# A change to a kernel

A Trainium2 kernel in raw Bass. Each change is traced through the code before it is run; then its result is given, and at the end why.

## The inputs

From the reference program:

~~~python
D_MODEL = 1024
BATCH = 1
SEQ = 512
DEPTH = 2
DEC_BATCH = 8
DEC_SEQ = 8
PAST_LEN = 2048
PAGE_SIZE = 128
N_A = DEPTH // 2
N_B = DEPTH - N_A
MEM_W = D_MODEL // 4
H_MEM = 4
MEM_HD = MEM_W // H_MEM
N_MEM = 256
RET_HD = 128
H_RET = (D_MODEL - MEM_W) // RET_HD
RET_W = H_RET * RET_HD
RET_CHUNK = 128
V_HD = 128
H_MLA = (D_MODEL - MEM_W) // V_HD
MLA_W = H_MLA * V_HD
Q_LORA = 384
KV_LORA = 256
NOPE = 128
ROPE = 64
Q_BLOCK = 128
D_FF = 4 * D_MODEL
ROPE_BASE = 10000.0
EPS = 1e-6
kernel_name = 'yoco_retention_mla_memory_decoder_step'
F32 = jnp.float32
~~~

The reference program's inputs, by name, type and shape:

~~~text
x_prompt: float32 [1, 512, 1024]
x_sample: float32 [8, 8, 1024]
mem_prompt: float32 [1, 256, 1024]
state_ret: float32 [1, 8, 6, 128, 128]
cache_mla: float32 [160, 128, 320]
cache_mem_k: float32 [2, 8, 256, 4, 64]
cache_mem_v: float32 [2, 8, 256, 4, 64]
page_table: int32 [8, 16]
a_norm1: float32 [1, 1024]
a_w_in: float32 [1, 1024, 3328]
a_w_out: float32 [1, 1024, 1024]
b_norm1: float32 [1, 1024]
b_w_in: float32 [1, 1024, 640]
b_q_norm: float32 [1, 384]
b_w_qb: float32 [1, 384, 1152]
b_w_out: float32 [1, 1024, 1024]
kv_norm: float32 [1024]
w_dkv: float32 [1024, 320]
kv_a_norm: float32 [256]
w_uk: float32 [6, 256, 128]
w_uv: float32 [6, 256, 128]
mem_norm: float32 [2, 1024]
w_mem_k: float32 [2, 1024, 256]
w_mem_v: float32 [2, 1024, 256]
mlp_norm: float32 [2, 1024]
w_up: float32 [2, 1024, 4096]
w_down: float32 [2, 4096, 1024]
final_norm: float32 [1024]
~~~

## The kernel

This version passes the check below. Parts that the changes do not touch are left out, as marked.

~~~python
from contextlib import ExitStack
import numpy as np
import concourse.bass as bass
from concourse import mybir
F32 = mybir.dt.float32
F32R = mybir.dt.float32r
I32 = mybir.dt.int32
ALU = mybir.AluOpType
ACT = mybir.ActivationFunctionType
AX = mybir.AxisListType.X
P = 128
D = 1024
KD = D // P
SEQ, NB, TS = 512, 8, 8
NS = NB * TS
ROWS = SEQ + NS
HALF = ROWS // 2
RT = SEQ // P
DEPTH = 2
H_MEM, MEM_HD, NMEM, MEM_W = 4, 64, 256, 256
H_RET, RET_W = 6, 768
H_MLA, Q_LORA, KV, NOPE, ROPE = 6, 384, 256, 128, 64
CKR = KV + ROPE
# ... lines 24 to 32 left out
MEM_UNITS = 2 * RT
UNITS = MEM_UNITS + RT * H_MLA
CHUNKS = 16
# ... lines 36 to 42 stand in the diff
NEW = NS
CHUNK = 512
M_MEM = 0
M_Z = M_MEM + 4 * DEPTH
M_OUT = [0, 0]
M_MLP = [0, 0]
M_OUT[0] = M_Z + 2 + 4 * H_RET
# ... lines 50 to 53 left out
M_OUT[1] = M_QB + H_MLA + H_MLA // 2
M_MLP[1] = M_OUT[1] + KD
M_END = M_MLP[1] + 2 * GROUP * NGROUP
NRAW = 4
# ... lines 58 to 62 left out
TILE = ROWS * 4
ACTS = KD * TILE
A_RES = BASE
A_XH = A_RES + ACTS
A_XL = A_XH + ACTS
A_MH = A_XL + ACTS
A_ML = A_MH + ACTS
A_RAW = A_ML + ACTS
A_WH = A_RAW + NRAW * KD * P * 4
A_WL = A_WH + NSPLIT * KD * P * 4
A_KT = A_WL + NSPLIT * KD * P * 4
A_MROW = A_KT + DEPTH * 2 * NMEM * 4
A_IDENT = A_MROW + DEPTH * 2 * 512 * 4
A_ONES = A_IDENT + 512
A_GAIN = A_ONES + 512
A_VEC = A_GAIN + 288
A_RSTD = A_VEC + 256
# ... lines 80 to 88 left out
        self.sem, self.n, self.lap, self.i, self.at = sem, 0, 0, None, 0
# ... lines 90 to 100 left out
def build(nc, t, o):
    with ExitStack() as ctx:
        def sb(name, shape, dtype, where):
            size = int(np.prod(shape[1:])) * 4
            assert where >= BASE and where % 32 == 0 and where + size <= SB_END, (name, where, size)
            return nc.alloc_sbuf_tensor_at(name, shape, dtype, offset=where)
        def sem(name):
            return ctx.enter_context(nc.semaphore(name))
# ... lines 109 to 111 left out
        mh = sb("mh", [P, KD, ROWS], F32R, A_MH)
        ml = sb("ml", [P, KD, ROWS], F32R, A_ML)
# ... lines 114 to 118 left out
        ident = sb("ident", [P, P], F32, A_IDENT)
# ... lines 120 to 164 left out
        memT = sb("memT", [P, KD, NMEM], F32, z0)
        vT = sb("vT", [P, 4, NMEM], F32, z0 + 4 * TILE)
# ... lines 167 to 172 stand in the diff
        newmask = takeB("newmask", [P, PAIRS, NEW])
# ... lines 174 to 177 left out
        qs = takeB("qs", [P, 6, NB, HT])
# ... lines 179 to 183 left out
        for layer in range(DEPTH):
# ... lines 185 to 201 left out
        qa = sb("qa", [P, 3, ROWS], F32, A_XH + 3 * TILE)
# ... lines 203 to 215 stand in the diff
        sO = sb("sO", [P, KV], F32, A_KT + 1024)
        ytmp = sb("ytmp", [P, KD, ROWS], F32, A_XH)
        yrow = [sb(f"yrow{n}", [P, D], F32, A_MH + n * D * 4) for n in range(RT + 1)]
        vec = sb("vec", [P, 64], F32, A_VEC)
        ps = ctx.enter_context(nc.psum_tensor("ps", [P, 8, 512], F32))
# ... lines 221 to 227 left out
        dve_own, act_own, pool_own = sem("dve_own"), sem("act_own"), sem("pool_own")
# ... lines 229 to 236 left out
        out_dma, y_out = sem("out_dma"), sem("y_out")
# ... lines 238 to 243 left out
        ms_sc, ms_max, ms_exp, ms_ptr, ms_pt, ms_pv, ms_o, ms_otr, ms_hi, ms_lo = (
            sem(f"ms_{n}") for n in ("sc", "max", "exp", "ptr", "pt", "pv", "o", "otr", "hi", "lo"))
        s0_in = sem("s0_in")
        s_out = sem("s_out")
        r_rows, r_act, r_dve, r_kv, r_os, r_state, r_o, r_osb = (
            sem(f"r_{n}") for n in ("rows", "act", "dve", "kv", "os", "state", "o", "osb"))
        r_cent, r_sq, r_var, r_std, r_mix, r_hi, r_lo = (
            sem(f"r_{n}") for n in ("cent", "sq", "var", "std", "mix", "hi", "lo"))
# ... lines 252 to 256 left out
        kv_ps, kv_act, kv_dve = sem("kv_ps"), sem("kv_act"), sem("kv_dve")
# ... lines 258 to 267 stand in the diff
        n_out = [0]
# ... lines 269 to 289 stand in the diff
            return w[0:k * P, col:col + P].rearrange("(k p) n -> p k n", p=P)
        @block.sync
        def _(sp):
            def load(m, src, i=None, k=KD):
                if m >= NRAW or i is not None:
                    sp.wait_ge(wlo_ready, at(m - NRAW + 1, i))
                sp.dma_start(raw[:, m % NRAW, 0:k, :], src).then_inc(w_loaded[m % NRAW], 16)
            sp.dma_start(ident[:, :], t["c_ident"]).then_inc(mem_in, 16)
            for n in range(2):
                sp.dma_start(memrow[:, n, :], t["mem_prompt"][0, P * n:P * n + P, :]).then_inc(mem_in, 16)
# ... lines 300 to 309 left out
            def out_and_mlp(layer, w_out):
                for j in range(KD):
                    load(M_OUT[layer] + j, wcols(w_out, P * j))
                m0 = M_MLP[layer]
                up, down = t["w_up"][layer], t["w_down"][layer]
                with sp.Fori(0, NGROUP) as i:
                    for j in range(GROUP):
                        load(m0 + j, up[:, bass.ds(i * (GROUP * P) + j * P, P)].rearrange("(k p) n -> p k n", p=P), i)
                    for j in range(KD):
                        load(m0 + GROUP + j, down[bass.ds(i * (GROUP * P), GROUP * P), P * j:P * j + P].rearrange("(k p) n -> p k n", p=P), i)
# ... lines 320 to 325 left out
            for n in range(2):
                sp.dma_start(raw[:, m % NRAW, :, 64 * n:64 * n + 64], kr_w).then_inc(w_loaded[m % NRAW], 16)
            for j in range(5):
                load(M_BIN + j, wcols(t["b_w_in"][0], P * j))
            sp.wait_ge(acc_ready, M_KV + 3)
            sp.dma_start(table[:, :], t["page_table"].rearrange("(a b) n -> a (b n)", a=1)).then_inc(table_in, 16)
            sp.wait_ge(table_in, 16)
            def load_pages(n):
                for bb in range(2):
# ... lines 335 to 341 stand in the diff
            for h in range(H_MLA):
                load(M_QB + h, wcols(wq, (NOPE + ROPE) * h, 3), k=3)
            for j in range(H_MLA // 2):
                m = M_QB + H_MLA + j
                sp.wait_ge(wlo_ready, m - NRAW + 1)
# ... lines 347 to 350 left out
            sp.wait_ge(acc_ready, M_OUT[1])
            sp.wait_ge(wlo_ready, M_OUT[1])
            for n in range(1, CHUNKS):
# ... lines 354 to 364 stand in the diff
                sp.wait_ge(y_row_act, n + 1)
                dst = o["y_p"][0, P * n:P * n + P, :] if n < RT else o["y_s"].rearrange("b t d -> (b t) d")
                sp.dma_start(dst, yrow[n][0:P if n < RT else NS, :]).then_inc(y_out, 16)
            sp.wait_ge(y_out, 16 * (RT + 1))
        loaded_value = {}
        double = {M_KV + 2} | {M_QB + H_MLA + j for j in range(H_MLA // 2)}
        total = [0] * NRAW
# ... lines 372 to 377 left out
        def _(pool):
# ... lines 379 to 392 left out
                def keys(b):
                    if b >= 4:
                        pool.wait_ge(ms_tr, NB * layer + b - 3)
                    pool.dma_start(m["kc"][:, b % 4], t["cache_mem_k"][layer, b].rearrange("(r p) h d -> p r (h d)", p=P)).then_inc(ms_kc[b % 4], 16)
# ... lines 397 to 429 left out
            pool.wait_ge(s_out, 32 * H_RET)
            pool.wait_ge(r_lo, H_RET)
# ... lines 432 to 435 left out
            pool.wait_ge(c_row, RT + 1)
# ... lines 437 to 462 stand in the diff
            def stats(squares):
# ... lines 464 to 543 left out
            def mem_samples(layer, side):
# ... lines 545 to 588 left out
                def back(G):
                    pe.wait_ge(ms_o, G + 1)
                    for j in range(2):
                        last = pe.transpose(ps[:, bank + 3, P * j:P * j + P], mb["OS"][:, P * j:P * j + P], ident[:, :])
                    last.then_inc(ms_otr, 1)
                G = 2 * layer
# ... lines 595 to 681 left out
            for k in range(2, 12):
# ... lines 683 to 699 stand in the diff
                stats((24, 45)[layer])
                m0, h0 = M_MLP[layer], GROUP * NGROUP * layer
                def group(i, base):
                    for j in range(GROUP):
                        dense(m0 + base + j, tiles(xh), tiles(xl), i=i, k=KD,
                              ready=(x_lo, lambda kk: x0 + kk + 1) if j == 0 else None)
                    for j in range(KD):
                        dense(m0 + base + GROUP + j, tiles(mh), tiles(ml), i=i, k=KD,
# ... lines 708 to 714 stand in the diff
            stats(34)
# ... lines 716 to 723 left out
            def turn(n):
# ... lines 725 to 729 left out
                bank = 4 + n % 2
                if n <= RT:
                    rows = P if n < RT else NS
# ... lines 733 to 745 left out
            def key_or_value(e):
                if e >= 4:
                    pe.wait_ge((kv_act, kv_dve)[e % 2], (e - 4) // 2 + 1)
                for c in range(2):
                    if e < H_MLA:
                        last = mm(ps[:, e % 4, 0:SEQ], uk[:, c, e, :], cT[:, c, 0:SEQ], start=(c == 0), stop=(c == 1))
                    else:
                        r, half = (e - H_MLA) // 2, (e - H_MLA) % 2
# ... lines 754 to 761 left out
            for c in range(2):
                for h in range(H_MLA):
                    last = mm(ps[:, 6 + c, NS * h:NS * h + NS], ukT[:, h, P * c:P * c + P], qn[:, h, SEQ:ROWS], start=True, stop=True)
# ... lines 765 to 773 stand in the diff
                if q < MEM_UNITS:
# ... lines 775 to 784 left out
            def unit_turn(q):
# ... lines 786 to 799 left out
            def unit_values(q):
# ... lines 801 to 812 left out
                else:
                    i, h = (q - MEM_UNITS) // H_MLA, (q - MEM_UNITS) % H_MLA
# ... lines 815 to 920 stand in the diff
                last = mm(ps[0:rows, 7, 64 * r:64 * r + 64], ss[:, P * r:P * r + rows], ones[:, 0:64], start=True, stop=True)
            last.then_inc(ss_ps, 1)
            pe.wait_ge(acc_free, M_END)
            pe.wait_ge(y_ready, KD)
            for n in range(2 * (RT + 1)):
                r, g = n // 2, n % 2
                rows = P if r < RT else NS
                if n >= 7:
                    pe.wait_ge((y_row_dve, y_row_act)[(n - 7) % 2], (n - 7) // 2 + 1)
# ... lines 930 to 933 left out
        def _(act):
            own = Count(act_own)
            def do(ins, count=own):
                ins.then_inc(count.sem, 1)
                count.n += 1
# ... lines 939 to 945 stand in the diff
                if m >= 2 or i is not None:
# ... lines 947 to 1006 left out
            def mem_samples(layer, side):
# ... lines 1008 to 1012 left out
                def turned(G):
                    act.wait_ge(ms_ptr, G + 1)
                    do(f(mb["PTS"][:, :, :], ps[:, 7, 0:256].rearrange("p (r c) -> p r c", r=2), ACT.Copy), C[ms_pt])
# ... lines 1016 to 1023 left out
                G = 2 * layer
# ... lines 1025 to 1131 left out
            def qb_tile(n):
                if M_QB + n + 1 < M_OUT[1]:
                    w_head(M_QB + n + 1)
                if n == 0:
# ... lines 1136 to 1138 left out
                    for c in range(2):
                        act.dma_start(uv[:, c, :, :], t["w_uv"][:, P * c:P * c + P, :].rearrange("h p n -> p h n")).then_inc(uv_in, 16)
            mem_samples(1, qb_tile)
            for e in range(0, ITEMS, 2):
                act.wait_ge(kv_ps, e + 1)
                if e < H_MLA:
                    do(f(kn[:, e, :], ps[:, e % 4, 0:SEQ], ACT.Copy), C[kv_act])
                else:
# ... lines 1147 to 1153 stand in the diff
                    act.wait_ge(u_tr, q - 1)
                v = 16 * (q % 2)
# ... lines 1156 to 1164 left out
            def unit_turn(q):
                if not 0 <= q < UNITS:
                    return
                act.wait_ge(u_tr, q + 1)
                if q >= 2:
                    act.wait_ge(u_pv, q - 1)
                keys = CHUNK if q < MEM_UNITS else P * ((q - MEM_UNITS) // H_MLA + 1)
                do(f(mPT[:, q % 2, 0:keys], ps[:, 2, 0:keys], ACT.Copy), C[u_pt])
            def unit_values(q):
                if not 0 <= q < UNITS or (q < MEM_UNITS and q % 2 == 0):
                    return
                act.wait_ge(u_pv, q + 1)
                if q < MEM_UNITS:
                    i = q // 2
                    do(f(mh[:, 6:8, P * i:P * i + P], ps[:, 3, 0:2 * P].rearrange("p (b r) -> p b r", b=2), ACT.Copy), C[u_hi])
# ... lines 1180 to 1211 stand in the diff
                if s % 5:
# ... lines 1213 to 1245 stand in the diff
            do(f(mh[:, 0:H_MLA, SEQ:ROWS], ps[:, 6, 0:H_MLA * NS].rearrange("p (h r) -> p h r", h=H_MLA), ACT.Copy), C[uv_hi])
# ... lines 1247 to 1250 left out
            act.wait_ge(y_inv, 1)
            for r in range(RT + 1):
                rows = P if r < RT else NS
# ... lines 1254 to 1256 left out
        def _(dve):
            own = Count(dve_own)
            def do(ins, count=own):
                ins.then_inc(count.sem, 1)
                count.n += 1
                dve.wait_ge(count.sem, count.value())
# ... lines 1263 to 1269 stand in the diff
                dve.wait_ge(whi_ready, at(m + 1, i))
# ... lines 1271 to 1351 left out
            def mem_samples(layer, side):
                mb, bank = mem[layer], 4
                def keys(b):
                    dve.wait_ge(ms_tr, NB * layer + b + 1)
                    do(copy(mb["kcT"][:, b % 2], ps[:, bank + b % 2, :].rearrange("p (j m) -> p j m", j=2)), C[ms_kT])
# ... lines 1357 to 1376 left out
                G = 2 * layer
# ... lines 1378 to 1568 left out
            for k in range(ITEMS):
                if k <= RT:
                    rows = P if k < RT else NS
# ... lines 1572 to 1576 left out
                if k % 2:
                    dve.wait_ge(kv_ps, k + 1)
                    if k < H_MLA:
                        do(copy(kn[:, k, :], ps[:, k % 4, 0:SEQ]), C[kv_dve])
# ... lines 1581 to 1587 stand in the diff
                            qr[64 * a:64 * a + 64, :, SEQ:ROWS].rearrange("p j (b t) -> p j b t", t=TS)))
            def latent_queries(half, which, c, count=own):
                rows, src = (slice(0, P), slice(0, P)) if half is None else (slice(64 * half[0], 64 * half[0] + 64), slice(64 * half[1], 64 * half[1] + 64))
                do(copy(qs[rows, which, :, :].rearrange("p b (h t) -> p h b t", t=TS),
                        ps[src, 6 + c, 0:H_MLA * NS].rearrange("p (h b t) -> p h b t", h=H_MLA, t=TS)), count)
            rope_queries(0, 2)
# ... lines 1594 to 1606 stand in the diff
                if q < MEM_UNITS:
                    do(dve.reduce_max(vec[:, v:v + 2], ps[:, q % 2, :].rearrange("p (b m) -> p b m", b=2), AX))
                    do(ts(vec[:, v + 4:v + 6], vec[:, v:v + 2], -MEM_SCALE, None, ALU.mult), C[u_max])
                else:
                    i = (q - MEM_UNITS) // H_MLA
                    last = ps[:, q % 2, P * i:P * i + P]
                    do(tt(last, last, diag[:, :], ALU.add))
                    do(dve.reduce_max(vec[:, v:v + 1], ps[:, q % 2, 0:P * (i + 1)], AX))
                    do(ts(vec[:, v + 4:v + 5], vec[:, v:v + 1], -MLA_SCALE, None, ALU.mult), C[u_max])
            def unit_norm(q):
# ... lines 1617 to 1628 left out
            def unit_values(q):
                if not 0 <= q < UNITS or (q < MEM_UNITS and q % 2 == 0):
                    return
                dve.wait_ge(u_hi, evicted(q))
                if q < MEM_UNITS:
                    i = q // 2
                    do(tt(ml[:, 6:8, P * i:P * i + P], ps[:, 3, 0:2 * P].rearrange("p (b r) -> p b r", b=2),
                          mh[:, 6:8, P * i:P * i + P].bitcast(F32), ALU.subtract), C[u_lo])
# ... lines 1637 to 1664 stand in the diff
                if s % 5 == 0:
                    do(tt(ps[:, 6, 0:NEW], ps[:, 6, 0:NEW], newmask[:, s // 5, :], ALU.add))
                do(dve.reduce_max(vec[:, 35:36], ps[:, 6, 0:width], AX))
                if s % 5:
                    do(ts(vec[:, 32 + s % 3:33 + s % 3], vec[:, 35:36], -MLA_SCALE, vec[:, 32 + (s - 1) % 3:33 + (s - 1) % 3], ALU.mult, ALU.min), C[l_max])
                else:
                    do(ts(vec[:, 32 + s % 3:33 + s % 3], vec[:, 35:36], -MLA_SCALE, None, ALU.mult), C[l_max])
            def sample_update(s):
# ... lines 1673 to 1720 stand in the diff
            out_and_mlp(1, None)
            dve.wait_ge(y_rms, 1)
            do(dve.reciprocal(vec[:, 56:56 + RT], vec[:, 48:48 + RT]))
            do(dve.reciprocal(vec[0:NS, 56 + RT:57 + RT], vec[0:NS, 48 + RT:49 + RT]), C[y_inv])
            for r in range(RT + 1):
                rows = P if r < RT else NS
# ... lines 1727 to 1758 left out
    for pair in range(4):
# ... lines 1760 to 1783 left out
~~~

## The check

Each version is built for the chip and then run in the instruction-level simulator with its race detector on. The run must end, and the outputs must be finite and agree with the reference within bounds. A version can fail by a data race, a semaphore race, a deadlock, NaN or inf, wrong values, a read of memory that it has not written, or a refusal by the build. The simulator fills memory that was never written with NaN and refuses most reads of bytes that still belong to an earlier tile.

## Change 1, to the kernel above

~~~diff
--- before.py
+++ after.py
@@ -36,7 +36,7 @@
 PAIRS = NB // 2
 ITEMS = H_MLA + 2 * RT
 HT = H_MLA * TS
-SLOT = [(0, 1, 2, 3)[n % 4] for n in range(CHUNKS - 1)] + [0]
+SLOT = [0] + [(1, 2, 3, 0, 4)[(n - 1) % 5] for n in range(1, CHUNKS)]
 Z_SIDES = {3: 0, 5: 1, 7: 2, 8: 3}
 GROUP = 8
 NGROUP = D_FF // (GROUP * P)
@@ -167,6 +167,7 @@
         takeB = area(A_FREE)
         cT = takeB("cT", [P, 2, ROWS])
         krz = takeB("krz", [P, 2, ROWS])
+        crow_at = takeB.where[0]
         crow = takeB("crow", [P, RT + 1, CKR])
         qr = takeB("qr", [P, H_MLA // 2, ROWS])
         diag = takeB("diag", [P, P])
@@ -203,13 +204,13 @@
         uv = sb("uv", [P, 2, H_MLA, P], F32, A_XH + 12288)
         uvs = sb("uvs", [P, 2, H_MLA, P], F32, A_XH)
         CH = 8 * CKR * 4
-        page_at = [A_XL + 3 * TILE, A_RAW, A_RAW + CH, A_RAW + 2 * CH]
-        pages = [sb(f"pages{n}", [P, 2, 4, CKR], F32, page_at[n]) for n in range(4)]
+        page_at = [(w, w + CH // 2) for w in (A_XL + 3 * TILE, A_RAW, A_RAW + CH, A_RAW + 2 * CH)] + [(crow_at, A_RSTD + 8192)]
+        pages = [[sb(f"pages{n}_{bb}", [P, 4, CKR], F32, page_at[n][bb]) for bb in range(2)] for n in range(5)]
         cTs = [sb(f"cTs{n}", [P, 20, P], F32, A_XH + n * CH) for n in range(2)]
         mE = sb("mE", [P, 2, CHUNK], F32, A_XH + 2 * CH)
         mPT = sb("mPT", [P, 2, CHUNK], F32, A_RSTD)
         sE = sb("sE", [P, 2, CHUNK], F32, A_RSTD + 4096)
-        ols = sb("ols", [P, 2, H_MLA, NS], F32, A_RSTD + 8192)
+        ols = sb("ols", [P, 2, H_MLA, NS], F32, A_MROW + 4096)
         sPT = sb("sPT", [P, 2, 4, P], F32, A_MROW)
         sA = sb("sA", [P, KV], F32, A_KT)
         table = sb("table", [1, NB * NPAGES], I32, A_XL + 17152)
@@ -258,10 +259,10 @@
         ab_ps, l_q = sem("ab_ps"), sem("l_q")
         u_sc, u_max, u_exp, u_norm, u_tr, u_pt, u_pv, u_hi, u_lo = (
             sem(f"u_{n}") for n in ("sc", "max", "exp", "norm", "tr", "pt", "pv", "hi", "lo"))
-        pg_in = [[sem(f"pg_in{n}_{bb}") for bb in range(2)] for n in range(4)]
+        pg_in = [[sem(f"pg_in{n}_{bb}") for bb in range(2)] for n in range(5)]
         uv_in, uvs_in, table_in = sem("uv_in"), sem("uvs_in"), sem("table_in")
-        l_tr, l_evA, l_evB, l_sc, l_max, l_exp, l_alpha, l_pv, l_o, l_fin = (
-            sem(f"l_{n}") for n in ("tr", "evA", "evB", "sc", "max", "exp", "alpha", "pv", "o", "fin"))
+        l_tr, l_keys_act, l_keys_dve, l_new, l_probs, l_back, l_sc, l_max, l_exp, l_alpha, l_pv, l_o, l_fin = (
+            sem(f"l_{n}") for n in ("tr", "keys_act", "keys_dve", "new", "probs", "back", "sc", "max", "exp", "alpha", "pv", "o", "fin"))
         uv_ps, uv_hi, uv_lo = sem("uv_ps"), sem("uv_hi"), sem("uv_lo")
         y_ready, y_rms, y_inv, y_tr, y_row_act, y_row_dve = sem("y_ready"), sem("y_rms"), sem("y_inv"), sem("y_tr"), sem("y_row_act"), sem("y_row_dve")
         block = ctx.enter_context(nc.Block())
@@ -269,21 +270,24 @@
         def chunk_step(n):
             return 5 * (n // 4) + 1 + n % 4
         t_order = []
-        for n in range(CHUNKS + 1):
+        for n in range(CHUNKS + 2):
             if n < CHUNKS:
-                t_order += [("keys", n, u) for u in range(4)]
-            if n:
-                t_order.append(("probs", chunk_step(n - 1), 0))
+                t_order += [("keys", n, u) for u in range(3)]
+            if n % 4 == 1 and n < CHUNKS:
+                t_order.append(("new", n // 4, 0))
             if n < CHUNKS:
-                t_order.append(("keys", n, 4))
-                if n % 4 == 0:
-                    t_order.append(("probs", 5 * (n // 4), 0))
-            if n and n % 4 == 0:
+                t_order += [("keys", n, u) for u in (3, 4)]
+            if n % 4 == 2 and n > 2:
                 t_order.append(("back", n // 4 - 1, 0))
+            if 0 < n <= CHUNKS:
+                t_order.append(("probs", n - 1, 0))
+        t_order.append(("back", PAIRS - 1, 0))
         t_at = {what: x for x, what in enumerate(t_order)}
         def t_done(what):
-            x = t_at[what]
-            return (l_evA, l_evB)[x % 2], x // 2 + 1
+            kind, n, u = what
+            if kind == "keys":
+                return (l_keys_dve, n + 1) if u == 3 else (l_keys_act, 4 * n + min(u, 3) + 1)
+            return {"new": l_new, "probs": l_probs, "back": l_back}[kind], n + 1
         def evicted(q):
             return (q + 1) // 2 if q < MEM_UNITS else MEM_UNITS // 2 + q - MEM_UNITS + 1
         def wcols(w, col, k=KD):
@@ -335,7 +339,7 @@
                     for g in range(4):
                         e = (2 * (n // 4) + bb) * NPAGES + 4 * (n % 4) + g
                         page = sp.value_load(table[0:1, e:e + 1], min_val=0, max_val=t["cache_mla"].shape[0] - 1)
-                        sp.dma_start(pages[SLOT[n]][:, bb, g, :],
+                        sp.dma_start(pages[SLOT[n]][bb][:, g, :],
                                      t["cache_mla"][bass.ds(page, 1), :, :].rearrange("a p n -> p (a n)")).then_inc(pg_in[SLOT[n]][bb], 16)
             load_pages(0)
             wq = t["b_w_qb"][0]
@@ -354,11 +358,11 @@
                 before = [x for x in range(n) if SLOT[x] == SLOT[n]]
                 if before:
                     sp.wait_ge(l_pv, chunk_step(before[-1]) + 1)
+                elif SLOT[n] == 4:
+                    sp.wait_ge(out_dma, 16 * (2 * DEPTH + 2))
+                    sp.wait_ge(u_sc, MEM_UNITS)
                 load_pages(n)
-            sp.wait_ge(l_sc, chunk_step(14) + 1)
-            for c in range(2):
-                sp.dma_start(uvs[:, c, :, :], t["w_uv"][:, P * c:P * c + P, :].rearrange("h p n -> p h n")).then_inc(uvs_in, 16)
-            sp.wait_ge(l_pv, chunk_step(14) + 1)
+            sp.wait_ge(l_pv, chunk_step(12) + 1)
             out_and_mlp(1, t["b_w_out"][0])
             for n in range(RT + 1):
                 sp.wait_ge(y_row_dve, n + 1)
@@ -437,26 +441,29 @@
             put(o["ckr_p"][0].rearrange("(r p) n -> p r n", p=P), crow[:, 0:RT, :])
             put(o["ckr_s"].rearrange("b t n -> (b t) n"), crow[0:NS, RT, :])
             pool.wait_ge(out_dma, 16 * n_out[0])
+            pool.wait_ge(l_sc, chunk_step(14) + 1)
+            for c in range(2):
+                pool.dma_start(uvs[:, c, :, :], t["w_uv"][:, P * c:P * c + P, :].rearrange("h p n -> p h n")).then_inc(uvs_in, 16)
         @block.tensor
         def _(pe):
             mm = pe.matmul
-            def dense(m, hi, lo, n=HALF, i=None, ready=None, k=None, part=None):
+            def dense(m, hi, lo, n=HALF, i=None, ready=None, k=None, part=None, half=None):
                 k = k or k_tiles(m)
                 part = part or range(k)
-                if 0 in part:
+                if 0 in part and half != 1:
                     pe.wait_ge(wlo_ready, at(m + 1, i))
                     if m >= 2 or i is not None:
                         pe.wait_ge(acc_free, at(m - 1, i))
                 s = m % NSPLIT
-                cols = (0,) if n != HALF else (0, HALF)
+                cols = ((0, 0),) if n != HALF else ((0, 0), (1, HALF)) if half is None else ((half, HALF * half),)
                 for kk in part:
                     if ready is not None:
                         pe.wait_ge(ready[0], ready[1](kk))
                     for nth, (w, x) in enumerate(((wh, hi), (wh, lo), (wl, hi))):
-                        for c, col in enumerate(cols):
+                        for c, col in cols:
                             last = mm(ps[:, 2 * (m % 2) + c, 0:n], w[:, s, kk, :], x(kk, col, n),
                                       start=(kk == 0 and nth == 0), stop=(kk == k - 1 and nth == 2))
-                if k - 1 in part:
+                if k - 1 in part and half != 0:
                     last.then_inc(acc_ready, 1)
             def tiles(a):
                 return lambda kk, col, n: a[:, kk, col:col + n]
@@ -683,17 +690,17 @@
                 mem_step(0, k)
                 if k in last_head:
                     last_head[k](H_RET - 1)
-            def out_and_mlp(layer, ready):
+            def out_and_mlp(layer):
                 if layer == 0:
                     pe.wait_ge(me_lo, RT)
-                else:
-                    pe.wait_ge(u_lo, evicted(UNITS - 1))
+                    pe.wait_ge(ms_lo, 2)
+                    for part in (range(H_RET - 1), range(H_RET - 1, KD)):
+                        for j in range(2):
+                            dense(M_OUT[0] + j, tiles(mh), tiles(ml), ready=(r_lo, lambda kk: min(kk + 1, H_RET)), part=part)
+                else:
                     pe.wait_ge(uv_lo, 1)
-                pe.wait_ge(ms_lo, 2 * (layer + 1))
-                heads = (ready, lambda kk: min(kk + 1, H_RET)) if ready is not None else None
-                for part in (range(H_RET - 1), range(H_RET - 1, KD)):
                     for j in range(2):
-                        dense(M_OUT[layer] + j, tiles(mh), tiles(ml), ready=heads, part=part)
+                        dense(M_OUT[1] + j, tiles(mh), tiles(ml), half=1)
                 for j in range(2, KD):
                     dense(M_OUT[layer] + j, tiles(mh), tiles(ml))
                 x0 = (8, 24)[layer]
@@ -708,7 +715,7 @@
                               ready=(h_lo, lambda kk: at(h0 + base // 2 + kk + 1, i, GROUP)) if j == 0 else None)
                 with pe.Fori(0, NGROUP) as i:
                     group(i, 0)
-            out_and_mlp(0, r_lo)
+            out_and_mlp(0)
             stats(32)
             for j in range(3):
                 dense(M_KV + j, tiles(xh), tiles(xl), ready=(x_lo, lambda kk: 16 + kk + 1) if j == 0 else None)
@@ -765,9 +772,8 @@
             last.then_inc(ab_ps, 1)
             pe.wait_ge(kv_act, ITEMS // 2)
             pe.wait_ge(kv_dve, ITEMS // 2)
-            pe.wait_ge(l_q, 1)
             def unit_scores(q):
-                if q >= UNITS:
+                if not 0 <= q < UNITS:
                     return
                 if q >= 2:
                     pe.wait_ge(u_exp, q - 1)
@@ -815,106 +821,117 @@
                     for j in range(i + 1):
                         last = mm(ps[:, 3, 0:P], vrowB[:, j, P * h:P * h + P], mPT[:, q % 2, P * j:P * j + P], start=(j == 0), stop=(j == i))
                 last.then_inc(u_pv, 1)
-            def turned(what):
-                x, (kind, n, u) = t_at[what], what
+            def turned(kind, n, u=0):
+                if (kind, n, u) not in t_at:
+                    return
+                x = t_at[kind, n, u]
                 if x >= 2:
-                    pe.wait_ge((l_evA, l_evB)[x % 2], x // 2)
+                    pe.wait_ge(*t_done(t_order[x - 2]))
                 bank = 4 + x % 2
                 if kind == "keys":
-                    pg = pages[SLOT[n]]
                     if u in (0, 2):
                         pe.wait_ge(pg_in[SLOT[n]][u // 2], 64 * SLOT[:n + 1].count(SLOT[n]))
                     for g in range(4):
                         bb, k, two = (4 * u + g) // 10, (4 * u + g) % 10 // 2, g % 2
-                        rows = pg[:, bb, 2 * two:2 * two + 2, :].rearrange("p g n -> p (g n)")
+                        rows = pages[SLOT[n]][bb][:, 2 * two:2 * two + 2, :].rearrange("p g n -> p (g n)")
                         last = pe.transpose(ps[:, bank, P * g:P * g + P], rows[:, P * k:P * k + P], ident[:, :])
                 elif kind == "probs":
-                    pe.wait_ge(l_exp, n + 1)
-                    if n % 5:
-                        for g in range(4):
-                            last = pe.transpose(ps[:, bank, P * g:P * g + P], sE[:, n % 2, P * g:P * g + P], ident[:, :])
-                    else:
-                        last = pe.transpose(ps[0:NEW, bank, 0:P], sE[:, n % 2, 0:NEW], ident[:, :])
+                    s = chunk_step(n)
+                    pe.wait_ge(l_exp, s + 1)
+                    for g in range(4):
+                        last = pe.transpose(ps[:, bank, P * g:P * g + P], sE[:, s % 2, P * g:P * g + P], ident[:, :])
+                elif kind == "new":
+                    pe.wait_ge(l_exp, 5 * n + 1)
+                    last = pe.transpose(ps[0:NEW, bank, 0:P], sE[:, n % 2, 0:NEW], ident[:, :])
                 else:
                     pe.wait_ge(l_fin, n + 1)
                     for c in range(2):
                         last = pe.transpose(ps[:, bank, P * c:P * c + P], sO[:, P * c:P * c + P], ident[:, :])
                 last.then_inc(l_tr, 1)
-            def sample_scores(s):
-                pair, k = s // 5, s % 5
+            def new_scores(n):
+                if not (0 <= n < CHUNKS and n % 4 == 0):
+                    return
+                pair, s = n // 4, 5 * (n // 4)
+                pe.wait_ge(l_q, 1)
                 if s:
                     pe.wait_ge(l_exp, s)
-                if k == 0:
+                for c in range(3):
+                    for bb in range(2):
+                        kk = cT[:, c, SEQ:ROWS] if c < 2 else krz[:, 0, SEQ:ROWS]
+                        last = mm(ps[64 * bb:64 * bb + HT, 6, 0:NEW], qs[:, c, 2 * pair + bb, :], kk, start=(c == 0), stop=(c == 2))
+                last.then_inc(l_sc, 1)
+            def page_scores(n):
+                if not 0 <= n < CHUNKS:
+                    return
+                s = chunk_step(n)
+                pe.wait_ge(l_q, 2)
+                pe.wait_ge(l_exp, s)
+                pe.wait_ge(l_keys_act, 4 * n + 4)
+                pe.wait_ge(l_keys_dve, n + 1)
+                for odd in range(2):
                     for c in range(3):
                         for bb in range(2):
-                            b = 2 * pair + bb
-                            kk = cT[:, c, SEQ:ROWS] if c < 2 else krz[:, 0, SEQ:ROWS]
-                            last = mm(ps[64 * bb:64 * bb + HT, 6, 0:NEW], qs[:, c, b, :], kk, start=(c == 0), stop=(c == 2))
-                else:
-                    n = 4 * pair + k - 1
-                    for u in (3, 4):
-                        pe.wait_ge(*t_done(("keys", n, u)))
-                    for odd in range(2):
-                        for c in range(3):
-                            for bb in range(2):
-                                x = 10 * bb + 2 * (2 * odd + c)
-                                last = mm(ps[64 * bb:64 * bb + HT, 6, :].rearrange("p (g o k) -> p o g k", g=2, o=2)[:, odd],
-                                          qs[:, 3 * odd + c, 2 * pair + bb, :], cTs[n % 2][:, x:x + 2, :],
-                                          start=(c == 0), stop=(c == 2))
+                            x = 10 * bb + 2 * (2 * odd + c)
+                            last = mm(ps[64 * bb:64 * bb + HT, 6, :].rearrange("p (g o k) -> p o g k", g=2, o=2)[:, odd],
+                                      qs[:, 3 * odd + c, 2 * (n // 4) + bb, :], cTs[n % 2][:, x:x + 2, :],
+                                      start=(c == 0), stop=(c == 2))
                 last.then_inc(l_sc, 1)
-            def sample_values(s):
-                pair, k = s // 5, s % 5
-                pe.wait_ge(*t_done(("probs", s, 0)))
+            def new_values(n):
+                if not (0 <= n < CHUNKS and n % 4 == 0):
+                    return
+                pair, s = n // 4, 5 * (n // 4)
+                pe.wait_ge(l_new, pair + 1)
                 if s:
                     pe.wait_ge(l_o, s)
-                if k == 0:
+                for bb in range(2):
+                    last = mm(ps[64 * bb:64 * bb + 64, 7, 0:KV], sPT[0:NEW, s % 2, 0, 64 * bb:64 * bb + 64], crow[0:NS, RT, 0:KV],
+                              start=True, stop=True)
+                last.then_inc(l_pv, 1)
+            def page_values(n):
+                if not 0 <= n < CHUNKS:
+                    return
+                s = chunk_step(n)
+                pe.wait_ge(l_probs, n + 1)
+                pe.wait_ge(l_o, s)
+                for g in range(4):
                     for bb in range(2):
-                        last = mm(ps[64 * bb:64 * bb + 64, 7, 0:KV], sPT[0:NEW, s % 2, 0, 64 * bb:64 * bb + 64], crow[0:NS, RT, 0:KV],
-                                  start=True, stop=True)
-                else:
-                    pg = pages[SLOT[4 * pair + k - 1]]
-                    for g in range(4):
-                        for bb in range(2):
-                            last = mm(ps[64 * bb:64 * bb + 64, 7, 0:KV], sPT[:, s % 2, g, 64 * bb:64 * bb + 64], pg[:, bb, g, 0:KV],
-                                      start=(g == 0), stop=(g == 3))
+                        last = mm(ps[64 * bb:64 * bb + 64, 7, 0:KV], sPT[:, s % 2, g, 64 * bb:64 * bb + 64], pages[SLOT[n]][bb][:, g, 0:KV],
+                                  start=(g == 0), stop=(g == 3))
                 last.then_inc(l_pv, 1)
-            for n in range(CHUNKS + 1):
-                more, new = n < CHUNKS, n < CHUNKS and n % 4 == 0
-                if new:
-                    sample_scores(5 * (n // 4))
-                if more:
-                    turned(("keys", n, 0))
-                    turned(("keys", n, 1))
-                unit_scores(2 * n)
-                if more:
-                    turned(("keys", n, 2))
-                    turned(("keys", n, 3))
-                unit_turn(2 * n - 1)
-                if n:
-                    turned(("probs", chunk_step(n - 1), 0))
-                    sample_values(chunk_step(n - 1))
-                if more:
-                    turned(("keys", n, 4))
-                unit_values(2 * n - 2)
-                if new:
-                    turned(("probs", 5 * (n // 4), 0))
-                    sample_values(5 * (n // 4))
-                if more:
-                    sample_scores(chunk_step(n))
+            for n in range(-1, CHUNKS + 2):
+                turned("keys", n, 0)
+                page_scores(n - 1)
+                turned("keys", n, 1)
+                turned("keys", n, 2)
+                page_values(n - 2)
+                unit_values(2 * (n - 1))
+                if n % 4 == 1:
+                    turned("new", n // 4)
+                unit_turn(2 * (n - 1) + 1)
+                turned("keys", n, 3)
                 unit_scores(2 * n + 1)
+                new_scores(n)
+                new_values(n - 1)
+                turned("keys", n, 4)
+                unit_scores(2 * (n + 1))
+                if n % 4 == 2 and n > 2:
+                    turned("back", n // 4 - 1)
                 unit_turn(2 * n)
-                unit_values(2 * n - 1)
-                if n and n % 4 == 0:
-                    turned(("back", n // 4 - 1, 0))
+                turned("probs", n - 1)
+                unit_values(2 * (n - 1) + 1)
+            pe.wait_ge(u_lo, evicted(UNITS - 1))
+            pe.wait_ge(ms_lo, 4)
+            dense(M_OUT[1], tiles(mh), tiles(ml), half=0)
+            turned("back", PAIRS - 1)
+            dense(M_OUT[1] + 1, tiles(mh), tiles(ml), half=0)
             pe.wait_ge(uvs_in, 32)
-            for n in range(PAIRS):
-                pe.wait_ge(*t_done(("back", n, 0)))
-            pe.wait_ge(l_o, 5 * PAIRS)
+            pe.wait_ge(l_back, PAIRS)
+            pe.wait_ge(l_exp, 5 * PAIRS)
             for h in range(H_MLA):
                 for c in range(2):
                     last = mm(ps[:, 6, NS * h:NS * h + NS], uvs[:, c, h, :], ols[:, c, h, :], start=(c == 0), stop=(c == 1))
             last.then_inc(uv_ps, 1)
-            out_and_mlp(1, None)
+            out_and_mlp(1)
             pe.wait_ge(sq_used, 53)
             for r in range(RT + 1):
                 rows = P if r < RT else NS
@@ -939,7 +956,7 @@
                 act.wait_ge(count.sem, count.value())
             C = {s: Count(s) for s in (whi_ready, x_hi, sq_ready, h_hi, std_ready, mem_hi, kv_rows, gate_tanh, me_exp, me_pt,
                                        me_hi, ms_exp, ms_pt, ms_hi, r_act, r_os, r_osb, r_sq, r_std, r_hi, qa_hi,
-                                       kv_act, u_exp, u_pt, u_hi, l_evA, l_exp, l_alpha, uv_hi, y_ready, y_rms, y_row_act)}
+                                       kv_act, u_exp, u_pt, u_hi, l_keys_act, l_new, l_exp, l_alpha, uv_hi, y_ready, y_rms, y_row_act)}
             f = act.activation
             def w_head(m, i=None):
                 act.wait_ge(w_loaded[m % NRAW], at(loaded_value[m], i, 16 * LAP // NRAW))
@@ -1147,7 +1164,7 @@
                     r, half = (e - H_MLA) // 2, (e - H_MLA) % 2
                     do(f(vrowB[:, r, 3 * P * half:3 * P * half + 3 * P], ps[:, e % 4, 0:3 * P], ACT.Copy), C[kv_act])
             def unit_exp(q):
-                if q >= UNITS:
+                if not 0 <= q < UNITS:
                     return
                 act.wait_ge(u_max, q + 1)
                 if q >= 2:
@@ -1180,32 +1197,28 @@
                 else:
                     i, h = (q - MEM_UNITS) // H_MLA, (q - MEM_UNITS) % H_MLA
                     do(f(mh[:, h, P * i:P * i + P], ps[:, 3, 0:P], ACT.Copy), C[u_hi])
-            def turned(what):
-                x, (kind, n, u) = t_at[what], what
-                if x % 2:
+            def keys(n, u):
+                if not 0 <= n < CHUNKS:
                     return
+                x = t_at["keys", n, u]
                 act.wait_ge(l_tr, x + 1)
-                if kind == "keys":
-                    if n >= 2:
-                        act.wait_ge(l_sc, chunk_step(n - 2) + 1)
-                    do(f(cTs[n % 2][:, 4 * u:4 * u + 4, :], ps[:, 4, :].rearrange("p (g k) -> p g k", g=4), ACT.Copy), C[l_evA])
-                elif kind == "probs":
-                    if n >= 2:
-                        act.wait_ge(l_pv, n - 1)
-                    if n % 5:
-                        do(f(sPT[:, n % 2, :, :], ps[:, 4, :].rearrange("p (g r) -> p g r", g=4), ACT.Copy), C[l_evA])
-                    else:
-                        do(f(sPT[0:NEW, n % 2, 0, :], ps[0:NEW, 4, 0:P], ACT.Copy), C[l_evA])
-                else:
-                    for bb in range(2):
-                        b = 2 * n + bb
-                        do(f(ols[:, :, :, TS * b:TS * b + TS],
-                             ps[:, 4, 0:2 * P].rearrange("p (c x) -> p c x", c=2)[:, :, 64 * bb:64 * bb + H_MLA * TS].rearrange("p c (h t) -> p c h t", t=TS),
-                             ACT.Copy), C[l_evA] if bb else own)
+                if n >= 2:
+                    act.wait_ge(l_sc, chunk_step(n - 2) + 1)
+                do(f(cTs[n % 2][:, 4 * u:4 * u + 4, :], ps[:, 4 + x % 2, :].rearrange("p (g k) -> p g k", g=4), ACT.Copy), C[l_keys_act])
+            def new_probs(n):
+                if not (0 <= n < CHUNKS and n % 4 == 0):
+                    return
+                x, s = t_at["new", n // 4, 0], 5 * (n // 4)
+                act.wait_ge(l_tr, x + 1)
+                if s >= 2:
+                    act.wait_ge(l_pv, s - 1)
+                do(f(sPT[0:NEW, s % 2, 0, :], ps[0:NEW, 4 + x % 2, 0:P], ACT.Copy), C[l_new])
             def sample_exp(s):
                 act.wait_ge(l_max, s + 1)
                 if s >= 2:
-                    act.wait_ge(l_tr, t_at["probs", s - 2, 0] + 1)
+                    old = t_at["new", (s - 2) // 5, 0] if (s - 2) % 5 == 0 else t_at["probs", 4 * ((s - 2) // 5) + (s - 2) % 5 - 1, 0]
+                    act.wait_ge(l_tr, old + 1)
+                    act.wait_ge(l_o, s - 1)
                 width = CHUNK if s % 5 else NEW
                 do(f(sE[:, s % 2, 0:width], ps[:, 6, 0:width], ACT.Exp, bias=vec[:, 32 + s % 3:33 + s % 3], scale=MLA_SCALE,
                      accum_out=vec[:, 36 + s % 2:37 + s % 2]), C[l_exp])
@@ -1213,33 +1226,24 @@
                     do(f(vec[:, 38 + s % 2:39 + s % 2], vec[:, 32 + (s - 1) % 3:33 + (s - 1) % 3], ACT.Exp,
                          bias=vec[:, 32 + s % 3:33 + s % 3], scale=-1.0), C[l_alpha])
             act.wait_ge(out_dma, 16 * 2 * DEPTH)
-            for n in range(CHUNKS + 1):
-                more, new = n < CHUNKS, n < CHUNKS and n % 4 == 0
-                if new:
+            for n in range(-1, CHUNKS + 1):
+                keys(n, 0)
+                unit_values(2 * (n - 2) + 1)
+                unit_turn(2 * (n - 1))
+                keys(n, 1)
+                keys(n, 2)
+                new_probs(n - 1)
+                if 0 <= n - 1 < CHUNKS:
+                    sample_exp(chunk_step(n - 1))
+                unit_values(2 * (n - 1))
+                unit_turn(2 * (n - 1) + 1)
+                keys(n, 4)
+                if 0 <= n < CHUNKS and n % 4 == 0:
                     sample_exp(5 * (n // 4))
-                if more:
-                    turned(("keys", n, 0))
-                    turned(("keys", n, 1))
-                unit_exp(2 * n)
-                if more:
-                    turned(("keys", n, 2))
-                    turned(("keys", n, 3))
-                unit_turn(2 * n - 1)
-                if n:
-                    turned(("probs", chunk_step(n - 1), 0))
-                if more:
-                    turned(("keys", n, 4))
-                unit_values(2 * n - 2)
-                if new:
-                    turned(("probs", 5 * (n // 4), 0))
-                if more:
-                    sample_exp(chunk_step(n))
                 unit_exp(2 * n + 1)
-                unit_turn(2 * n)
-                unit_values(2 * n - 1)
-                if n and n % 4 == 0:
-                    turned(("back", n // 4 - 1, 0))
-            act.wait_ge(l_pv, chunk_step(14) + 1)
+                unit_exp(2 * (n + 1))
+            unit_values(UNITS - 1)
+            act.wait_ge(l_pv, chunk_step(13) + 1)
             w_head(M_OUT[1])
             w_head(M_OUT[1] + 1)
             act.wait_ge(uv_ps, 1)
@@ -1263,7 +1267,7 @@
             C = {s: Count(s) for s in (wlo_ready, acc_free, xT_taken, sq_used, mem_lo, x_lo, h_lo,
                                        me_max, me_norm, me_lo, ms_q, ms_kT, ms_max, ms_o, ms_lo, r_dve, r_state, r_diag, r_mix, r_lo,
                                        c_done, c_row, qa_lo, qr_ready, uk_T, kv_dve, l_q, u_max, u_norm, u_lo,
-                                       l_evB, l_max, l_o, l_fin, uv_lo, y_inv, y_row_dve)}
+                                       l_keys_dve, l_probs, l_back, l_max, l_o, l_fin, uv_lo, y_inv, y_row_dve)}
             C[x_lo].n = KD
             tt, stt, ts, copy = dve.tensor_tensor, dve.scalar_tensor_tensor, dve.tensor_scalar, dve.tensor_copy
             def w_tail(m, i=None):
@@ -1581,7 +1585,8 @@
                     else:
                         r, half = (k - H_MLA) // 2, (k - H_MLA) % 2
                         do(copy(vrowB[:, r, 3 * P * half:3 * P * half + 3 * P], ps[:, k % 4, 0:3 * P]), C[kv_dve])
-            do(dve.memset(qs[:, :, :, :], 0.0))
+            do(dve.memset(qs[64:P, 2, :, :], 0.0))
+            do(dve.memset(qs[0:64, 3, :, :], 0.0))
             def rope_queries(half, which):
                 for a in range(2):
                     do(copy(qs[64 * half:64 * half + 64, which, :, :].rearrange("p b (j a t) -> p a j b t", a=2, t=TS)[:, a],
@@ -1594,13 +1599,13 @@
             rope_queries(1, 5)
             dve.wait_ge(ab_ps, 1)
             latent_queries(None, 0, 0)
-            latent_queries(None, 1, 1)
+            latent_queries(None, 1, 1, C[l_q])
             latent_queries((1, 0), 3, 0)
             latent_queries((0, 1), 4, 0)
             latent_queries((1, 0), 4, 1)
             latent_queries((0, 1), 5, 1, C[l_q])
             def unit_max(q):
-                if q >= UNITS:
+                if not 0 <= q < UNITS:
                     return
                 v = 16 * (q % 2)
                 dve.wait_ge(u_sc, q + 1)
@@ -1637,28 +1642,31 @@
                 else:
                     i, h = (q - MEM_UNITS) // H_MLA, (q - MEM_UNITS) % H_MLA
                     do(tt(ml[:, h, P * i:P * i + P], ps[:, 3, 0:P], mh[:, h, P * i:P * i + P].bitcast(F32), ALU.subtract), C[u_lo])
-            def turned(what):
-                x, (kind, n, u) = t_at[what], what
-                if x % 2 == 0:
+            def keys(n, u):
+                if not 0 <= n < CHUNKS:
                     return
+                x = t_at["keys", n, u]
                 dve.wait_ge(l_tr, x + 1)
-                if kind == "keys":
-                    if n >= 2:
-                        dve.wait_ge(l_sc, chunk_step(n - 2) + 1)
-                    do(copy(cTs[n % 2][:, 4 * u:4 * u + 4, :], ps[:, 5, :].rearrange("p (g k) -> p g k", g=4)), C[l_evB])
-                elif kind == "probs":
-                    if n >= 2:
-                        dve.wait_ge(l_pv, n - 1)
-                    if n % 5:
-                        do(copy(sPT[:, n % 2, :, :], ps[:, 5, :].rearrange("p (g r) -> p g r", g=4)), C[l_evB])
-                    else:
-                        do(copy(sPT[0:NEW, n % 2, 0, :], ps[0:NEW, 5, 0:P]), C[l_evB])
-                else:
-                    for bb in range(2):
-                        b = 2 * n + bb
-                        do(copy(ols[:, :, :, TS * b:TS * b + TS],
-                                ps[:, 5, 0:2 * P].rearrange("p (c x) -> p c x", c=2)[:, :, 64 * bb:64 * bb + H_MLA * TS].rearrange("p c (h t) -> p c h t", t=TS)),
-                           C[l_evB] if bb else own)
+                if n >= 2:
+                    dve.wait_ge(l_sc, chunk_step(n - 2) + 1)
+                do(copy(cTs[n % 2][:, 4 * u:4 * u + 4, :], ps[:, 4 + x % 2, :].rearrange("p (g k) -> p g k", g=4)), C[l_keys_dve])
+            def probs(n):
+                if not 0 <= n < CHUNKS:
+                    return
+                x, s = t_at["probs", n, 0], chunk_step(n)
+                dve.wait_ge(l_tr, x + 1)
+                if s >= 2:
+                    dve.wait_ge(l_pv, s - 1)
+                do(copy(sPT[:, s % 2, :, :], ps[:, 4 + x % 2, :].rearrange("p (g r) -> p g r", g=4)), C[l_probs])
+            def back(n):
+                x = t_at["back", n, 0]
+                dve.wait_ge(l_tr, x + 1)
+                dve.wait_ge(u_pv, MEM_UNITS)
+                for bb in range(2):
+                    b = 2 * n + bb
+                    do(copy(ols[:, :, :, TS * b:TS * b + TS],
+                            ps[:, 4 + x % 2, 0:2 * P].rearrange("p (c x) -> p c x", c=2)[:, :, 64 * bb:64 * bb + H_MLA * TS].rearrange("p c (h t) -> p c h t", t=TS)),
+                       C[l_back] if bb else own)
             def sample_max(s):
                 dve.wait_ge(l_sc, s + 1)
                 width = CHUNK if s % 5 else NEW
@@ -1673,48 +1681,44 @@
                 dve.wait_ge(l_pv, s + 1)
                 total = vec[:, 36 + s % 2:37 + s % 2]
                 if s % 5 == 0:
+                    do(copy(vec[:, 40:41], total))
                     do(copy(sA[:, :], ps[:, 7, 0:KV]), C[l_o])
-                    do(copy(vec[:, 40:41], total))
                 else:
                     dve.wait_ge(l_alpha, s - s // 5)
                     alpha = vec[:, 38 + s % 2:39 + s % 2]
+                    do(stt(vec[:, 40:41], vec[:, 40:41], alpha, total, ALU.mult, ALU.add))
                     do(stt(sA[:, :], sA[:, :], alpha, ps[:, 7, 0:KV], ALU.mult, ALU.add), C[l_o])
-                    do(stt(vec[:, 40:41], vec[:, 40:41], alpha, total, ALU.mult, ALU.add))
                 if s % 5 == 4:
                     do(dve.reciprocal(vec[:, 41:42], vec[:, 40:41]))
+                    if s >= 5:
+                        dve.wait_ge(l_tr, t_at["back", s // 5 - 1, 0] + 1)
                     do(ts(sO[:, :], sA[:, :], vec[:, 41:42], None, ALU.mult), C[l_fin])
             dve.wait_ge(out_dma, 16 * 2 * DEPTH)
-            for n in range(CHUNKS + 1):
-                more, new = n < CHUNKS, n < CHUNKS and n % 4 == 0
-                if new:
+            for n in range(-1, CHUNKS + 1):
+                probs(n - 2)
+                if 0 <= n - 2 < CHUNKS and (n - 2) % 4 == 0:
+                    sample_update(5 * ((n - 2) // 4))
+                unit_norm(2 * (n - 1) + 1)
+                unit_norm(2 * n)
+                unit_values(2 * (n - 2) + 1)
+                if 0 <= n - 1 < CHUNKS:
+                    sample_max(chunk_step(n - 1))
+                if 0 <= n - 2 < CHUNKS:
+                    sample_update(chunk_step(n - 2))
+                keys(n, 3)
+                unit_values(2 * (n - 1))
+                if 0 <= n < CHUNKS and n % 4 == 0:
                     sample_max(5 * (n // 4))
-                if more:
-                    turned(("keys", n, 0))
-                    turned(("keys", n, 1))
-                unit_max(2 * n)
-                unit_norm(2 * n - 1)
-                if more:
-                    turned(("keys", n, 2))
-                    turned(("keys", n, 3))
-                if n:
-                    turned(("probs", chunk_step(n - 1), 0))
-                if more:
-                    turned(("keys", n, 4))
-                if n:
-                    sample_update(chunk_step(n - 1))
-                unit_norm(2 * n)
-                unit_values(2 * n - 2)
-                if new:
-                    turned(("probs", 5 * (n // 4), 0))
-                    sample_update(5 * (n // 4))
-                if more:
-                    sample_max(chunk_step(n))
                 unit_max(2 * n + 1)
-                unit_values(2 * n - 1)
-                if n and n % 4 == 0:
-                    turned(("back", n // 4 - 1, 0))
+                if n % 4 == 2 and n > 2:
+                    back(n // 4 - 1)
+                unit_max(2 * (n + 1))
+            probs(CHUNKS - 1)
+            unit_values(UNITS - 1)
             w_tail(M_OUT[1])
+            sample_update(chunk_step(CHUNKS - 1))
             w_tail(M_OUT[1] + 1)
+            back(PAIRS - 1)
             dve.wait_ge(uv_hi, 1)
             do(tt(ml[:, 0:H_MLA, SEQ:ROWS], ps[:, 6, 0:H_MLA * NS].rearrange("p (h r) -> p h r", h=H_MLA),
                   mh[:, 0:H_MLA, SEQ:ROWS].bitcast(F32), ALU.subtract), C[uv_lo])
~~~

### Trace

1. Hunks in order.
- `SLOT`: five page slots, 0,1,2,3,0,4,1,2,3,0,4,1,2,3,0,4.
- `crow_at`: address of `crow`.
- `page_at`/`pages`: per-bb tiles of 5120 B; slot 4 lies at `crow_at` and `A_RSTD + 8192`. `ols` moves to `A_MROW + 4096`.
- Semaphores: `pg_in` gets a fifth row; `l_evA/B` become `l_keys_act`, `l_keys_dve`, `l_new`, `l_probs`, `l_back`.
- `t_order`, `t_done`: new order of transposes in banks 4 and 5.
- sp: slot-4 waits; raw reuse after `chunk_step(12)`. Pool: `uvs` loads.
- `dense(half=)`, `out_and_mlp`: the first two output tiles split in halves, banks 0 to 3.
- PE, ACT and DVE loops are skewed from n=-1; banks 6 and 7 hold scores and values.
- `qs` memset reduced; `l_q` counts to 2; `sO`, totals and `sample_exp` waits change.

2. Does `t_order` match PE issue? For n=5 the list gives keys 0,1,2, new 1, keys 3,4, probs 4; PE issues the same. For n=6: keys 0..4, back 0, probs 5, also the same. n=16 gives probs 15, then back 3 stands last; PE issues it between the two `half=0` calls. n=-1 and 17 give no entry, so `turned` returns. `t_done` for keys: ACT takes u 0,1,2,4, counts 4n+1..4n+4; DVE takes u=3, count n+1. Bank x%2 is rewritten only after x-2 was evicted. Closed.

3. Do step-counted semaphores rise in step order? PE scores: n=0 new (0), n=1..4 pages 0..3 (1..4), n=4 new (5), n=5 page 4 (6). Values: n=1 new (0), n=2..5 (1..4), n=5 new (5), n=6 (6). ACT exps and DVE updates: step 4 update at n=5, step 5 at the head of n=6, step 6 later in n=6. All agree.

4. Page slots. Chunk 4 waits `l_pv` 2 (chunk 0), chunk 6 waits 3, chunk 9 waits 7 (chunk 4), chunk 14 waits 13, chunk 15 waits for chunk 10. `pg_in` expects 64 × uses. Each wait is met at least one PE iteration before the chunk's first transpose.

5. Raw reuse: `l_pv >= chunk_step(12)+1` = 17 leaves chunk 13 (step 17, slot 3) unread. Does raw touch slot 3? CH = 10240, so slot 3 starts at A_RAW+20480; raw is 4·8·128·4 = 16384 B. It touches slots 1 and 2 only (chunks 11 and 12). The split weights from A_RAW+16384 on do touch slot 3, but ACT waits `l_pv` 18 first and DVE's tail waits `whi_ready`. Closed.

6. Slot 4. Half 0 covers 4·320·4 = 5120 B = `crow` rows 0..3; `new_values` reads row RT at offset 5120, disjoint. The outputs read rows 0..3; sp waits `out_dma` 96 = four plus two puts. The put count is left out. Half 1 ends at A_RSTD+13312; `mPT` and `sE` end at 8192. What else lives there is left out; `sp.wait_ge(u_sc, MEM_UNITS)` fits prompt memory queries. u_sc 8 is reached at n=3, before chunk 5 is needed. The definition of `takeB.where` is left out.

7. `ols` takes 3072 B in A_MROW+4096..7168; `sPT` ends at 4096. Layer-1 memory rows are guarded by `dve.wait_ge(u_pv, MEM_UNITS)`.

8. `qs` coverage: which 0 and 1 full; 2 rows 0:64 rope and 64:P memset; 3 rows 0:64 memset and 64:P latent; 4 from two halves; 5 latent plus rope. No unwritten row.

9. Does `new_scores(0)`, gated by `l_q` 1, overwrite bank 6 while `latent_queries((1, 0), 3, 0)` still reads it? The `l_q` wait alone permits that. But before it PE issues keys (0,2), which waits `l_keys_act` 1. ACT's keys(0,0) follows its `unit_exp(0)` at n=-1, which waits `u_max` 1. DVE's `unit_max(0)` follows all latent copies, each waited on through `do`. So PE is ordered behind those reads. The same chain protects bank 7 and the `cTs` and `mE` writes. The early `unit_scores(0)` uses bank 0, freed by `kv_act`/`kv_dve`.

10. Deadlock at a boundary, n=5. ACT `sample_exp(6)` waits `l_o` 5, the update of step 4, made by DVE in the same trip. It needs `page_values(3)`, which PE issues after keys 0,1,2; those need ACT keys 0 and DVE `probs(3)`, both earlier. PE's "new" needs exp 5 from n=4. `new_probs(4)` then follows. `sample_max(6)` needs `page_scores(4)`, issued earlier. `new_values(4)` waits `l_o` 5, which is met. No cycle.

11. Unit stream at trip n: PE values 2n-2 (ACT turn 2n-2, hi/lo 2n-3 are early), turn 2n-1 (norm 2n-1 at DVE head), scores 2n+1 (exp 2n-1) and 2n+2 (exp 2n), turn 2n (norm 2n, ACT turn 2n-1), values 2n-1 (evicted 2n-2). ACT exp 2n+2 waits turn 2n; DVE `unit_max(2n+2)` needs only its scores. The n=-1 and tail trips run into guards; PE's own guards in turn and values are left out, but negative q was already passed to them.

12. Statistics. `vec[36+s%2]` and `vec[38+s%2]` are overwritten by exp s only after `l_o` s-1, and the update now reads total and alpha before its `l_o` increment. `vec[32+s%3]`: max s follows score s, which follows exp s-1, hence alpha s-2. `sE` s%2 waits for the old transpose: s=7 looks up new 1. `sPT` waits `l_pv` s-1. `sO` waits for the previous back's `l_tr`.

13. `uvs` on Pool: 6144 B at A_XH over `cTs0`; last reader chunk 14, gated by `l_sc` 19. Chunk 15 uses `cTs1`.

14. Tail. DVE runs `probs(15)`, values 31, `w_tail`, update 19, `w_tail`, back 3. PE does page values 15 at n=17, then half 0 after `u_lo` and `ms_lo`. Half 0 reads columns 0:288; ACT later writes `mh` columns 512:576. `acc_ready` rises only at half 1, in tile order, after `uv_lo`. Half 0 of tile +1 needs `acc_free` = M_OUT[1], already reached. Bank 6 for the final product waits `l_exp` 20; bank 7 is not touched, so dropping `l_o` is harmless. `l_back` 4 covers `ols`.

15. No fault is found in printed lines. The riskiest access is `new_scores(0)` into bank 6 after `l_q` 1; it is closed by `pe.wait_ge(*t_done(t_order[x - 2]))` through ACT's `act.wait_ge(u_max, q + 1)`. The remaining doubt is what occupies A_RSTD+8192..13312 and the number of puts. The forecast is a pass.

Verdict before the run: it passes the check (chance of passing: 83 in 100).

### Result

The version passed the check. It also gave the right result on a Trainium2 chip.

## Why change 1 passed

A near version failed with a data race:

~~~text
RaceCondition: Single-core race (core 0)
WRITE(vec_156) without proper synchronization with prior op READ(vec_156) which is DVE instruction #792, but this WRITE is only synchronized with DVE instructions through #791.
[cut]
~~~

From that version to this one:

~~~diff
--- before.py
+++ after.py
@@ -1682,11 +1682,11 @@
                 total = vec[:, 36 + s % 2:37 + s % 2]
                 if s % 5 == 0:
+                    do(copy(vec[:, 40:41], total))
                     do(copy(sA[:, :], ps[:, 7, 0:KV]), C[l_o])
-                    do(copy(vec[:, 40:41], total))
                 else:
                     dve.wait_ge(l_alpha, s - s // 5)
                     alpha = vec[:, 38 + s % 2:39 + s % 2]
+                    do(stt(vec[:, 40:41], vec[:, 40:41], alpha, total, ALU.mult, ALU.add))
                     do(stt(sA[:, :], sA[:, :], alpha, ps[:, 7, 0:KV], ALU.mult, ALU.add), C[l_o])
-                    do(stt(vec[:, 40:41], vec[:, 40:41], alpha, total, ALU.mult, ALU.add))
                 if s % 5 == 4:
                     do(dve.reciprocal(vec[:, 41:42], vec[:, 40:41]))
~~~

The tightest spot is the pair boundary. ACT's `sample_exp(6)` overwrites `vec[:, 36 + s % 2:37 + s % 2]` and `vec[:, 38 + s % 2:39 + s % 2]`, the columns of step 4. DVE issues `sample_max(6)` before `sample_update(4)` in trip n=5, so `l_max` does not cover the reads of step 4. Only `act.wait_ge(l_o, s - 1)`, here 5, orders them. It does so because both column-40 instructions now precede the `sA` instruction that increments `l_o`. Steps 11 and 16 are alike.

In the near version `C[l_o]` sat on the `sA` instruction and the read of `total` came after it. The message says the write is synchronized only through DVE #791 while the read is #792. Likely #791 is the `sA` `stt`, #792 the following `stt` on `vec[:, 40:41]`, and the writer `sample_exp(6)`; the message names neither the writer nor the step.

The kernel before the change had that late read too. There `sample_update(chunk_step(n - 1))` preceded `sample_max(chunk_step(n))`, and `act.wait_ge(l_max, s + 1)` covered it.

The rule comes from the message and the code: a semaphore covers only what precedes its increment. The Trainium skill likewise has engine-attached updates fire on completion of their own instruction.

The trace in hindsight. The forecast was right. Step 12 decided it: the columns are overwritten "only after `l_o` s-1", and the update "now reads total and alpha before its `l_o` increment". Step 10 found the critical trip, with exp 6 waiting for `l_o` 5. Step 15 put another access first, the early `new_scores(0)` into bank 6; its chain through `u_max` recounts correctly. The pass in the simulator's check speaks against the two doubts that step 15 carries over from step 6, the contents of `A_RSTD + 8192` onward and the put count, both resting on left-out lines. Step 11 also rested on left-out guards.

To carry over. When a change lets one engine's next maximum run ahead of the previous update, check at the pair boundary that every read of a reused column comes before the increment the overwriting engine waits for.
